# A change to a kernel

A Trainium2 kernel in raw Bass. Each change is traced through the code before it is run; then its result is given, and at the end why.

## The inputs

From the reference program:

~~~python
D_MODEL = 1024
BATCH = 1
SEQ = 1024
DEPTH = 2
GRID_W = 64
CTX_LEN = 256
EPS = 1e-6
HY_GROUPS = 4
D_HY = 256
HY_ORDER = 2
HY_BANDS = 16
HY_EMB = 1 + 2 * HY_BANDS
HY_FFN = 64
HY_DECAY_TARGET = 1e-2
HY_FAST_DECAY = 0.3
HY_SLOW_DECAY = 1.5
HY_FILTER_SCALE = 0.07
SG_GROUPS = 4
D_SG = 256
SG_GROUP_DIM = D_SG // SG_GROUPS
SG_CHUNK = 128
ATT_HEADS = 4
QK_DIM = 64
V_DIM = 128
D_ATT = ATT_HEADS * V_DIM
ATT_BLOCK = 128
ROPE_PAIRS = QK_DIM // 4
ROPE_BASE = 10000.0
D_MIX = D_HY + D_SG + D_ATT
IN_A = 3 * D_HY
IN_B = 2 * D_SG
IN_C = 2 * ATT_HEADS * 2 * QK_DIM + D_ATT
D_IN = IN_A + IN_B + IN_C
D_FF = 2816
kernel_name = 'hybrid_hyena_gmlp_diffattn_dit_block'
~~~

The reference program's inputs, by name, type and shape:

~~~text
x: float32 [1, 1024, 1024]
c: float32 [1, 1024]
ctx: float32 [1, 256, 1024]
c_ctx: float32 [1024]
w_mod: float32 [2, 1024, 6144]
b_mod: float32 [2, 6144]
norm1_g: float32 [2, 1024]
w_in: float32 [2, 1024, 2816]
hy_conv_w: float32 [2, 3, 768]
hy_conv_b: float32 [2, 768]
hy_w1: float32 [2, 33, 64]
hy_b1: float32 [2, 64]
hy_w2: float32 [2, 64, 64]
hy_b2: float32 [2, 64]
hy_w3: float32 [2, 64, 1024]
hy_freq: float32 [2, 64]
hy_bias: float32 [2, 2, 256]
sg_ln_g: float32 [2, 4, 64]
sg_ln_b: float32 [2, 4, 64]
sg_w: float32 [2, 4, 128, 128]
sg_b: float32 [2, 4, 128]
q_norm_g: float32 [2, 64]
k_norm_g: float32 [2, 64]
lam_q1: float32 [2, 64]
lam_k1: float32 [2, 64]
lam_q2: float32 [2, 64]
lam_k2: float32 [2, 64]
subln_g: float32 [2, 128]
w_out: float32 [2, 1024, 1024]
norm2_g: float32 [2, 1024]
ffn_w_up: float32 [2, 1024, 5632]
ffn_conv_w: float32 [2, 3, 5632]
ffn_conv_b: float32 [2, 5632]
ffn_w_down: float32 [2, 2816, 1024]
~~~

## The kernel

This version passes the check below. Parts that the changes do not touch are left out, as marked.

~~~python
import math
from contextlib import ExitStack
import numpy as np
import concourse.bass as bass
from concourse import mybir
F32 = mybir.dt.float32
F32R = mybir.dt.float32r
ACT = mybir.ActivationFunctionType
ALU = mybir.AluOpType
AX = mybir.AxisListType
P = 128
D = 1024
KT = D // P
L = 1024
LC = 256
T = L + LC
TB = T // P
DEPTH = 2
EPS = 1e-6
NIN = 2816 // P
NFF = 2816 // P
HEADS = 4
Q0, K0, V0 = 10, 14, 18
CH_L = [(0, 512), (512, 512)]
CH_T = [(0, 512), (512, 512), (1024, 256)]
LAM_INIT = [0.8 - 0.6 * math.exp(-0.3 * l) for l in range(DEPTH)]
# ... lines 27 to 31 left out
COLS = {}
# ... lines 33 to 35 left out
    COLS[_n] = _at
    _at += _w
NCOL = _at
FWD_COLS = 2 * 512 + 3 * 1536
CF_COLS = 4 * 512
class Tally:
    def __init__(self, sem):
        self.sem = sem
        self.base = 0
    def at(self, n):
        return n + self.base
def dft_constants():
    r = np.arange(256)
    fwd, inv = [], []
    for f1 in (0, 4, 1, 2, 3):
        n2 = 128 if f1 in (0, 4) else 256
# ... lines 52 to 63 left out
        else:
            fwd += [c.reshape(2, P, 256), s.reshape(2, P, 256), -s.reshape(2, P, 256)]
            ct, st = 2 * c.T / 2048, 2 * s.T / 2048
# ... lines 67 to 78 left out
def filter_constants():
    f32 = np.float32
    zs, ds = [], []
    for n in (L, LC):
# ... lines 83 to 92 left out
        ds.append(np.concatenate([dec, db]))
    z = np.ascontiguousarray(np.concatenate(zs).T)
    d = np.concatenate(ds).reshape(20, P, 256).transpose(1, 0, 2).reshape(P, -1)
    return z, np.ascontiguousarray(d)
def square_constants():
    ident = np.eye(P)
    ones = np.ones((P, P))
    blk = np.kron(np.eye(2), np.ones((64, 64)))
# ... lines 101 to 106 left out
    return np.concatenate([ident, ones, blk, rot], axis=1).astype(np.float32)
def rope_constants():
    inv = (10000.0 ** (-np.arange(16, dtype=np.float32) / 16)).astype(np.float32)
    t = np.arange(L)
# ... lines 111 to 114 left out
class Core:
    def __init__(self, nc, dram, ctx):
        self.nc, self.dram, self.ctx = nc, dram, ctx
        self.tallies = {}
# ... lines 119 to 133 stand in the diff
    def tally(self, name):
        if name not in self.tallies:
            self.tallies[name] = Tally(self.ctx.enter_context(self.nc.semaphore(name)))
        return self.tallies[name]
def load_phase(k):
    nc, xT, ps = k.nc, k.xT, k.psum
    s_const, s_row = k.tally("const_in"), [k.tally("row_in0"), k.tally("row_in1")]
    s_tr, s_ev = k.tally("load_turned"), k.tally("load_kept")
    with k.sbuf("rows", [P, 2, D], F32) as rows, nc.Block() as block:
        @block.sync
        def _(sp):
            sp.dma_start(k.sq[:, :, :], k.dram["squares"].rearrange("p (a b) -> p a b", a=4)).then_inc(s_const.sem, 16)
            sp.dma_start(k.cT[:, :], k.dram["ccols"]).then_inc(s_const.sem, 16)
            for b in range(TB):
                if b >= 2:
                    sp.wait_ge(s_tr.sem, s_tr.at(b - 1))
                src = k.dram["x"][b * P:(b + 1) * P, :] if b < 8 else k.dram["ctx"][(b - 8) * P:(b - 7) * P, :]
# ... lines 151 to 169 left out
                                ).then_inc(s_ev.sem, 1)
    s_const.base += 32
    s_tr.base += TB
# ... lines 173 to 240 stand in the diff
        self.banks, self.sq, self.rms, self.xh, self.slots = banks, sq, rms, xh, xh.shape[1]
        names = ("norm_sq", "norm_sum", "norm_rms", "norm_rinv", "norm_xr", "norm_h", "norm_hi", "norm_lo")
        self.s_sq, self.s_sum, self.s_rms, self.s_rinv, self.s_xr, self.s_h, self.s_hi, self.s_lo = (k.tally(x) for x in names)
    def scalar(self, act):
        k, n, xT, chunks = self.k, self.n, self.k.xT, self.chunks
        for c, (t0, w) in enumerate(chunks):
            for j in range(KT):
# ... lines 248 to 250 left out
                act.activation(self.sq[:, m % 2, :w], xT[:, j, t0:t0 + w], ACT.Square).then_inc(self.s_sq.sem, 1)
            act.wait_ge(self.s_sum.sem, self.s_sum.at(KT * (c + 1)))
            act.activation(self.rms[:, c, :w], self.banks[c][:, :w], ACT.Sqrt, bias=k.eps[:, 0:1], scale=1.0 / D
                           ).then_inc(self.s_rms.sem, 1)
        for c, (t0, w) in enumerate(chunks):
            a = 0 if t0 < L else 1
            for j in range(KT):
# ... lines 258 to 260 left out
                act.activation(x, x, ACT.Identity, bias=k.mod[:, 24 * n + j, a:a + 1], scale=k.scale[:, n, j, a:a + 1]
# ... lines 262 to 264 left out
    def tensor(self, pe):
        for c, (t0, w) in enumerate(self.chunks):
            for j in range(KT):
                pe.wait_ge(self.s_sq.sem, self.s_sq.at(c * KT + j + 1))
                pe.matmul(self.banks[c][:, :w], self.k.ones, self.sq[:, (c * KT + j) % 2, :w], start=j == 0,
                          stop=j == KT - 1).then_inc(self.s_sum.sem, 1)
    def chunk_ready(self, pe, c):
        pe.wait_ge(self.s_lo.sem, self.s_lo.at(KT * (c + 1)))
    def vector(self, dve):
        xT, ahead = self.k.xT, self.slots - 1
        def low(m):
            (t0, w), j = self.chunks[m // KT], m % KT
            dve.wait_ge(self.s_hi.sem, self.s_hi.at(m + 1))
            dve.tensor_tensor(self.hl[:, j, t0:t0 + w], self.xh[:, m % self.slots, :w],
                              self.hh[:, j, t0:t0 + w].bitcast(F32), ALU.subtract).then_inc(self.s_lo.sem, 1)
        for c, (t0, w) in enumerate(self.chunks):
            dve.wait_ge(self.s_rms.sem, self.s_rms.at(c + 1))
            dve.reciprocal(self.rms[:, c, :w], self.rms[:, c, :w]).then_inc(self.s_rinv.sem, 1)
            dve.wait_ge(self.s_rinv.sem, self.s_rinv.at(c + 1))
            for j in range(KT):
                m = c * KT + j
                if m >= self.slots:
                    dve.wait_ge(self.s_lo.sem, self.s_lo.at(m - self.slots + 1))
                dve.tensor_tensor(self.xh[:, m % self.slots, :w], xT[:, j, t0:t0 + w], self.rms[:, c, :w], ALU.mult
                                  ).then_inc(self.s_xr.sem, 1)
                if m >= ahead:
                    low(m - ahead)
        M = KT * len(self.chunks)
        for m in range(M - ahead, M):
            low(m)
    def done(self):
        m = KT * len(self.chunks)
        for s in (self.s_sq, self.s_sum, self.s_xr, self.s_h, self.s_hi, self.s_lo):
            s.base += m
        for s in (self.s_rms, self.s_rinv):
            s.base += len(self.chunks)
# ... lines 301 to 326 left out
def is_first(i):
    return isinstance(i, int) and i == 0
def out_projection_phase(k, l, chunks, hh, hl):
    nc, xT, ps = k.nc, k.xT, k.psum
    wv = k.dram["w_out"][l].rearrange("(k p) n -> p k n", p=P)
    W = chunks[-1][0] + chunks[-1][1]
    s_w = [k.tally("w_in0"), k.tally("w_in1")]
    s_hi, s_lo, s_mm, s_ev = k.tally("w_hi"), k.tally("w_lo"), k.tally("tile_done"), k.tally("tile_kept")
# ... lines 335 to 340 stand in the diff
        def _(sp):
            def fetch(i, s):
# ... lines 343 to 348 stand in the diff
            def split(i, s):
                act.wait_ge(s_w[s].sem, s_w[s].at(i * 16 + 16))
                if not is_first(i):
                    act.wait_ge(s_mm.sem, s_mm.at(i * 2 + s - 1))
# ... lines 353 to 355 left out
        def _(dve):
            def split(i, s):
                dve.wait_ge(s_hi.sem, s_hi.at(i * 2 + s + 1))
# ... lines 359 to 364 stand in the diff
                    gate = k.mod[:, bass.ds(i * 2 + (s + 16), 1), a]
# ... lines 366 to 377 stand in the diff
                                            hh[:, kk, t0:t0 + w], hl[:, kk, t0:t0 + w], kk == 0, kk == KT - 1)
                last.then_inc(s_mm.sem, 1)
            in_pairs(pe, KT, products)
    for s in (s_hi, s_lo, s_mm, s_ev):
# ... lines 382 to 387 stand in the diff
    first = CH_T if both else CH_L
    segs = [(0, Q0, first, None), (Q0, HEADS, first, "qn"), (K0, HEADS, CH_T, "kn"), (V0, HEADS, CH_T, None)]
    width = lambda seg: seg[2][-1][0] + seg[2][-1][1]
    s_w = [k.tally("w_in0"), k.tally("w_in1")]
    s_hi, s_lo, s_mm, s_ev = k.tally("w_hi"), k.tally("w_lo"), k.tally("tile_done"), k.tally("tile_kept")
    s_out = [k.tally("tile_out0"), k.tally("tile_out1")]
    s_xout, s_rope = k.tally("x_out"), k.tally("rope_in")
    s_sq, s_sum, s_rms, s_rinv, s_n, s_cos, s_rot, s_sin, s_fin = (k.tally(x) for x in (
        "qk_sq", "qk_sum", "qk_rms", "qk_rinv", "qk_normed", "qk_cos", "qk_rot", "qk_sin", "qk_done"))
# ... lines 397 to 406 stand in the diff
            for g, seg in enumerate(segs):
                pairs = seg[1] // 2
                def pair(i, last=False):
# ... lines 410 to 413 left out
                    elif g + 1 < len(segs):
                        ahead(g + 1, 0, 0)
                    body(g, i, 1)
                pair(0)
                if pairs > 2:
                    with eng.Fori(1, pairs - 1) as i:
                        pair(i)
                pair(pairs - 1, True)
# ... lines 422 to 427 stand in the diff
        @block.sync
        def _(sp):
            def fetch(g, i, s):
                n = number(g, i, s)
# ... lines 432 to 437 stand in the diff
            tiles(sp, fetch, none)
            sp.wait_ge(s_xout.sem, s_xout.at(16))
        @block.gpsimd
        def _(pool):
            pool.wait_ge(s_rope.sem, s_rope.at(16))
            def store(g, i, s):
                n, W = number(g, i, s), width(segs[g])
                if segs[g][3]:
                    pool.wait_ge(s_n.sem, s_n.at(n - Q0 + 1))
                    if not (segs[g][3] == "qn" and is_first(i) and s == 0):
                        pool.wait_ge(s_fin.sem, s_fin.at(n - Q0))
                    pool.tensor_tensor(cosb[:, :], st[:, s, 0:L], rope[:, 0, :], ALU.mult).then_inc(s_cos.sem, 1)
# ... lines 450 to 452 left out
                pool.dma_start(k.dram["p_mid"][bass.ds(n * P, P), 0:W], st[:, s, 0:W]).then_inc(s_out[s].sem, 16)
# ... lines 454 to 457 left out
        def _(act):
            def split(g, i, s):
                n = number(g, i, s)
                act.wait_ge(s_w[s].sem, s_w[s].at(i * 16 + (16 + 8 * segs[g][0])))
                if not opening(g, i):
                    act.wait_ge(s_mm.sem, s_mm.at(n - 1))
                act.activation(wh[:, s, :, :], wr[:, s, :, :], ACT.Copy).then_inc(s_hi.sem, 1)
# ... lines 465 to 470 stand in the diff
                if segs[g][3]:
                    m = n - Q0
                    act.wait_ge(s_ev.sem, s_ev.at(n + 1))
                    if not (segs[g][3] == "qn" and is_first(i) and s == 0):
                        act.wait_ge(s_fin.sem, s_fin.at(m))
                    act.activation(sq[:, 0:W], st[:, s, 0:W], ACT.Square).then_inc(s_sq.sem, 1)
                    act.wait_ge(s_sum.sem, s_sum.at(m + 1))
                    act.activation(rms[:, 0:W], acc[s][:, 0:W], ACT.Sqrt, bias=k.eps[:, 0:1], scale=1.0 / 64
                                   ).then_inc(s_rms.sem, 1)
            split(0, 0, 0)
            norm.scalar(act)
            tiles(act, split, keep)
        @block.vector
        def _(dve):
            def split(g, i, s):
                n = number(g, i, s)
                dve.wait_ge(s_hi.sem, s_hi.at(n + 1))
                dve.tensor_tensor(wl[:, s, :, :], wr[:, s, :, :], wh[:, s, :, :].bitcast(F32), ALU.subtract
# ... lines 489 to 494 stand in the diff
                dve.wait_ge(s_rms.sem, s_rms.at(m + 1))
                dve.reciprocal(rms[:, 0:W], rms[:, 0:W]).then_inc(s_rinv.sem, 1)
                dve.wait_ge(s_rinv.sem, s_rinv.at(m + 1))
                dve.scalar_tensor_tensor(st[:, s, 0:W], st[:, s, 0:W], k.cols[:, COLS[name]:COLS[name] + 1], rms[:, 0:W],
                                         ALU.mult, ALU.mult).then_inc(s_n.sem, 1)
                dve.wait_ge(s_rot.sem, s_rot.at(m + 1))
                dve.tensor_tensor(sq[:, 0:L], acc[s][:, 0:L], rope[:, 1, :], ALU.mult).then_inc(s_sin.sem, 1)
                dve.wait_ge(s_sin.sem, s_sin.at(m + 1))
                dve.wait_ge(s_cos.sem, s_cos.at(m + 1))
                dve.tensor_tensor(st[:, s, 0:L], cosb[:, :], sq[:, 0:L], ALU.add).then_inc(s_fin.sem, 1)
            split(0, 0, 0)
# ... lines 506 to 511 stand in the diff
                n, chunks, m = number(g, i, s), segs[g][2], number(g, i, s) - Q0 - 1
                head_before = before(g, i, s)[3] and not (g == 0)
                pe.wait_ge(s_lo.sem, s_lo.at(n + 1))
                if not opening(g, i):
# ... lines 516 to 519 left out
                for c, (t0, w) in enumerate(chunks):
                    if opening(g, i) and s == 0:
                        norm.chunk_ready(pe, c)
                    for kk in range(KT):
                        last = three_passes(pe, acc[s][:, t0:t0 + w], wh[:, s, kk, :], wl[:, s, kk, :],
# ... lines 525 to 530 stand in the diff
                            last = pe.matmul(acc[1 - s][:, u0:u0 + v], k.blk, sq[:, u0:u0 + v], start=True, stop=True)
                        last.then_inc(s_sum.sem, 1)
                    if head_before and c == 1:
                        pe.wait_ge(s_n.sem, s_n.at(m + 1))
                        for u0, v in CH_L:
                            last = pe.matmul(acc[1 - s][:, u0:u0 + v], k.rot, st[:, 1 - s, u0:u0 + v], start=True, stop=True)
                        last.then_inc(s_rot.sem, 1)
# ... lines 538 to 543 stand in the diff
        s.base += 16 * (NIN // 2)
    for s in (s_sq, s_sum, s_rms, s_rinv, s_n, s_cos, s_rot, s_sin, s_fin):
        s.base += 8
    s_xout.base += 16
    s_rope.base += 16
def split_phase(k, W, hh, hl):
    nc = k.nc
    s_in, s_hi, s_lo = [k.tally("mix_in0"), k.tally("mix_in1")], k.tally("mix_hi"), k.tally("mix_lo")
    s_x = k.tally("x_in")
    with k.sbuf("mixraw", [P, 2, T], F32) as raw, nc.Block() as block:
        @block.sync
        def _(sp):
            sp.dma_start(k.xT[:, :, 0:W], k.dram["x_mid"].rearrange("(j p) t -> p j t", p=P)[:, :, 0:W]
                         ).then_inc(s_x.sem, 16)
            for j in range(KT):
                if j >= 2:
                    sp.wait_ge(s_lo.sem, s_lo.at(j - 1))
                sp.dma_start(raw[:, j % 2, 0:W], k.dram["m_mid"][j * P:(j + 1) * P, 0:W]).then_inc(s_in[j % 2].sem, 16)
# ... lines 562 to 568 left out
        def _(dve):
            for j in range(KT):
                dve.wait_ge(s_hi.sem, s_hi.at(j + 1))
                dve.tensor_tensor(hl[:, j, 0:W], raw[:, j % 2, 0:W], hh[:, j, 0:W].bitcast(F32), ALU.subtract
                                  ).then_inc(s_lo.sem, 1)
# ... lines 574 to 578 left out
def ffn_phase(k, l, chunks, hh, hl):
    nc, xT, ps = k.nc, k.xT, k.psum
    W = chunks[-1][0] + chunks[-1][1]
    NG, NCH = NFF // 2, len(chunks)
    up = k.dram["ffn_w_up"][l].rearrange("(k p) n -> p k n", p=P)
    down = k.dram["ffn_w_down"][l].rearrange("(k p) n -> p k n", p=P)
    s_w = [k.tally("w_in0"), k.tally("w_in1")]
    s_hi, s_lo, s_mm = k.tally("w_hi"), k.tally("w_lo"), k.tally("tile_done")
    s_mid, s_left, s_conv, s_silu = (k.tally(x) for x in ("conv_mid", "conv_left", "conv_done", "gate_silu"))
# ... lines 588 to 591 left out
    with ExitStack() as ctx:
        sb = lambda name, shape, dt=F32: ctx.enter_context(k.sbuf(name, shape, dt))
# ... lines 594 to 598 left out
        norm = Norm(k, 1, chunks, hh, hl, [ps[:, 1536 + 512 * c:2048 + 512 * c] for c in range(3)],
                    room[:, 0:1024].rearrange("p (a t) -> p a t", a=2), room[:, 1024:2560].rearrange("p (a t) -> p a t", a=3),
                    dr[:, :, :, :].rearrange("p (a b) c d -> p a (b c d)", a=2))
        block = ctx.enter_context(nc.Block())
# ... lines 603 to 618 left out
        def _(sp):
            def fetch_up(g, i):
                if not (is_first(g) and i < 2):
                    sp.wait_ge(s_lo.sem, s_lo.at(g * 4 + i - 1))
                col = (g * 2 + (i // 2 + (i % 2) * NFF)) * P
                sp.dma_start(wr[:, i % 2, :, :], up[:, :, bass.ds(col, P)]).then_inc(s_w[i % 2].sem, 16)
# ... lines 625 to 630 left out
            def turn(g, par, last):
                if isinstance(g, int) and g == 1:
                    sp.wait_ge(norm.s_lo.sem, norm.s_lo.at(KT * NCH))
# ... lines 634 to 645 left out
        def _(act):
            def split_up(g, i):
                act.wait_ge(s_w[i % 2].sem, s_w[i % 2].at(g * 32 + 16 * (i // 2 + 1)))
                if not (is_first(g) and i < 2):
                    act.wait_ge(s_mm.sem, s_mm.at(g * 4 + i - 1))
# ... lines 651 to 657 left out
            def conv(g, i, par):
                act.wait_ge(s_mm.sem, s_mm.at(g * 4 + i + 1))
# ... lines 660 to 662 left out
                act.activation(cc[:, i % 2, 0:W], acc[i % 2], ACT.Identity, bias=vec("fcb", 0, g, i),
                               scale=vec("fcw", 1, g, i)).then_inc(s_mid.sem, 1)
                if i % 2 == 0:
                    act.wait_ge(s_conv.sem, s_conv.at(g * 4 + i + 1))
                    act.activation(cc[:, 0, 0:W], cc[:, 0, 0:W], ACT.Silu).then_inc(s_silu.sem, 1)
# ... lines 668 to 689 left out
        def _(dve):
            def split_up(g, i):
                dve.wait_ge(s_hi.sem, s_hi.at(g * 4 + i + 1))
                dve.tensor_tensor(wl[:, i % 2, :, :], wr[:, i % 2, :, :], wh[:, i % 2, :, :].bitcast(F32), ALU.subtract
                                  ).then_inc(s_lo.sem, 1)
            def split_down(g, i):
                for o in (2 * i, 2 * i + 1):
                    dve.wait_ge(s_dh.sem, s_dh.at(g * 8 + o + 1))
                    dve.tensor_tensor(dl[:, o % 4, :, :], dr[:, o % 4, :, :], dh[:, o % 4, :, :].bitcast(F32),
                                      ALU.subtract).then_inc(s_dl.sem, 1)
# ... lines 700 to 707 left out
            def conv(g, i, par):
# ... lines 709 to 719 left out
                if i % 2:
                    dve.wait_ge(s_conv.sem, s_conv.at(g * 4 + i + 1))
                    dve.wait_ge(s_silu.sem, s_silu.at(g * 2 + i // 2 + 1))
                    dve.tensor_tensor(cc[:, 1, 0:W], cc[:, 0, 0:W], cc[:, 1, 0:W], ALU.mult).then_inc(s_f.sem, 1)
                    dve.wait_ge(s_fh.sem, s_fh.at(g * 2 + i // 2 + 1))
                    dve.tensor_tensor(fl[:, par, i // 2, 0:W], cc[:, 1, 0:W],
                                      fh[:, par, i // 2, 0:W].bitcast(F32), ALU.subtract).then_inc(s_fl.sem, 1)
# ... lines 727 to 748 left out
        def _(pe):
# ... lines 750 to 762 left out
            def turn(g, par, last):
                for i in range(4):
                    pe.wait_ge(s_lo.sem, s_lo.at(g * 4 + i + 1))
# ... lines 766 to 773 left out
                    ins.then_inc(s_mm.sem, 1)
# ... lines 775 to 811 left out
    base, kts = 1024 + 1536 * f, range(2)
# ... lines 813 to 816 left out
class Chain:
    def __init__(self, eng, tally):
        self.eng, self.tally, self.n = eng, tally, 0
# ... lines 820 to 826 left out
    nc, ps = k.nc, k.psum
# ... lines 828 to 884 left out
def filter_phase(k, l, both, kc):
    nc, ps = k.nc, k.psum
    NB = 20 if both else 16
    N = NB * P
    s_in, s_mm, s_sin, s_blk = k.tally("fil_in"), k.tally("fil_mm"), k.tally("fil_sin"), k.tally("fil_block")
    s_dve = k.tally("fil_step")
    with ExitStack() as ctx:
        sb = lambda name, shape, dt=F32: ctx.enter_context(k.sbuf(name, shape, dt))
# ... lines 893 to 896 left out
        block = ctx.enter_context(nc.Block())
# ... lines 898 to 979 left out
    nc, ps = k.nc, k.psum
# ... lines 981 to 1035 left out
def longconv_phase(k, main, o, sig, gate, fw, iv, ka, kb, k0, result):
    nc, ps = k.nc, k.psum
    NF, NV = (8, 8) if main else (2, 1)
    steps = 32 if main else 1
# ... lines 1040 to 1161 left out
def hyena_phases(k, l, both):
    with ExitStack() as ctx:
        sb = lambda name, shape, dt=F32: ctx.enter_context(k.sbuf(name, shape, dt))
# ... lines 1165 to 1190 left out
def gating_phase(k, l, both):
    nc, ps = k.nc, k.psum
    W, NB = (T, TB) if both else (L, 8)
    s_in, s_w, s_gelu, s_tr, s_ev = [k.tally(f"sg_in{i}") for i in range(4)], k.tally("sgw_in"), k.tally("sg_gelu"), \
        k.tally("sg_turned"), k.tally("sg_kept")
    s_dve, s_sq, s_mm, s_back, s_ok, s_out = k.tally("sg_step"), k.tally("sg_sqrt"), k.tally("sg_mixed"), \
        k.tally("sg_back"), k.tally("sg_staged"), k.tally("sg_out")
    with ExitStack() as ctx:
        sb = lambda name, shape, dt=F32: ctx.enter_context(k.sbuf(name, shape, dt))
        pt, ut, vt = sb("sgp", [P, 4, T]), sb("sgu", [P, TB, 256]), sb("sgv", [P, TB, 256])
        wt, ln, sq = sb("sgw", [P, 4, P]), sb("sgln", [P, 2, 256]), sb("sgsq", [P, TB, 256])
        mean, var, st = sb("sgmean", [P, TB, 4]), sb("sgvar", [P, TB, 4]), sb("sgst", [P, 2, T])
        block = ctx.enter_context(nc.Block())
# ... lines 1204 to 1292 left out
def k_phase(k, both, q2, kh, kl):
    nc = k.nc
    s_q, s_in, s_hi, s_lo = k.tally("q2_in"), [k.tally("k2_in0"), k.tally("k2_in1")], k.tally("k_hi"), k.tally("k_lo")
# ... lines 1296 to 1329 left out
def v_phase(k, vh, vl):
    nc, ps = k.nc, k.psum
    s_in, s_tr, s_hi, s_lo = [k.tally("v_in0"), k.tally("v_in1")], k.tally("v_turned"), k.tally("v_hi"), k.tally("v_lo")
    with k.sbuf("vraw", [P, 2, T]) as raw, nc.Block() as block:
        @block.sync
        def _(sp):
            for h in range(HEADS):
                if h >= 2:
                    sp.wait_ge(s_tr.sem, s_tr.at(h - 1))
                sp.dma_start(raw[:, h % 2, :], k.dram["p_mid"][(V0 + h) * P:(V0 + h + 1) * P, :]).then_inc(s_in[h % 2].sem, 16)
        @block.tensor
        def _(pe):
            for h in range(HEADS):
                pe.wait_ge(s_in[h % 2].sem, s_in[h % 2].at(16 * (h // 2 + 1)))
                if h >= 2:
                    pe.wait_ge(s_lo.sem, s_lo.at(h - 1))
# ... lines 1346 to 1357 left out
        def _(dve):
            for h in range(HEADS):
                dve.wait_ge(s_hi.sem, s_hi.at(h + 1))
                dve.tensor_tensor(vl[:, :, h * P:(h + 1) * P],
                                  ps[:, (h % 2) * 2048:(h % 2) * 2048 + T].rearrange("p (b c) -> p b c", c=P),
                                  vh[:, :, h * P:(h + 1) * P].bitcast(F32), ALU.subtract).then_inc(s_lo.sem, 1)
# ... lines 1364 to 1367 left out
def attend_phase(k, q0, nq, k0, q2, kh, kl, vh, vl, oraw, ss):
    nc, ps = k.nc, k.psum
# ... lines 1370 to 1374 left out
    (s_qh, s_ql, s_sc, s_mx, s_nm, s_ex, s_rd, s_rt, s_cb, s_tr, s_hi, s_lo, s_pv, s_osq, s_ok) = (k.tally(x) for x in names)
# ... lines 1376 to 1378 left out
    with ExitStack() as ctx:
        sb = lambda name, shape, dt=F32: ctx.enter_context(k.sbuf(name, shape, dt))
# ... lines 1381 to 1385 left out
        block = ctx.enter_context(nc.Block())
        S = [ps[:, 0:NK], ps[:, 1536:1536 + NK]]
# ... lines 1388 to 1391 left out
                def at(i, h=h):
                    if isinstance(i, int) and not 0 <= h * nq + i < NU:
                        return None
                    return (h + (i == nq) - (i == -1), i % nq) if isinstance(i, int) else (h, i)
# ... lines 1396 to 1410 left out
        def _(act):
            def stage(n, unit):
# ... lines 1413 to 1422 left out
            def exp(n, c):
# ... lines 1424 to 1426 left out
                act.activation(e[:, c, 0:NK], S[c], ACT.Exp, bias=mx[:, c:c + 1], scale=0.125,
                               accum_out=den[:, bass.ds(n, 1), c]).then_inc(s_ex.sem, 1)
            def round_(n, this, before, after):
# ... lines 1430 to 1441 left out
                if past(n, 2):
# ... lines 1443 to 1445 left out
                    act.activation(junk[:, :], oraw[:, bass.ds(n - 2, 1), :].rearrange("p a c -> p (a c)"), ACT.Square,
                                   accum_out=ss[:, bass.ds(n - 2, 1)]).then_inc(s_osq.sem, 1)
# ... lines 1448 to 1453 left out
        def _(dve):
            def stage(n, unit):
# ... lines 1456 to 1458 left out
            def maximum(n, c):
# ... lines 1460 to 1462 left out
                dve.tensor_scalar(mx[:, c:c + 1], mx[:, c:c + 1], -0.125, None, ALU.mult).then_inc(s_nm.sem, 1)
            def low(n, j):
                dve.wait_ge(s_hi.sem, s_hi.at(n * NGR + j + 1))
                b0, w = groups[j][0], len(groups[j])
                dve.tensor_tensor(al[:, b0:b0 + w, :], TR[j % 2][:, 0:w * P].rearrange("p (b c) -> p b c", c=P),
                                  ah[:, b0:b0 + w, :].bitcast(F32), ALU.subtract).then_inc(s_lo.sem, 1)
            def round_(n, this, before, after):
# ... lines 1470 to 1492 left out
                if before:
                    dve.wait_ge(s_pv.sem, s_pv.at(n))
                    dve.tensor_scalar(oraw[:, bass.ds(n - 1, 1), :].rearrange("p a c -> p (a c)"), O,
                                      den[:, bass.ds(n - 1, 1), 2], None, ALU.mult).then_inc(s_ok.sem, 1)
# ... lines 1497 to 1499 left out
        def _(pe):
# ... lines 1501 to 1511 left out
            def turn_blocks(n):
                pe.wait_ge(s_cb.sem, s_cb.at(n + 1))
                for j, blocks in enumerate(groups):
                    if j >= 2:
                        pe.wait_ge(s_lo.sem, s_lo.at(n * NGR + j - 1))
                    elif j == 0 and past(n, 1):
                        pe.wait_ge(s_lo.sem, s_lo.at(n * NGR))
# ... lines 1519 to 1523 left out
            def value_product(n, h):
                if past(n, 1):
                    pe.wait_ge(s_ok.sem, s_ok.at(n))
                for j, blocks in enumerate(groups):
                    if j or NGR == 1:
                        pe.wait_ge(s_lo.sem, s_lo.at(n * NGR + j + 1))
                    else:
                        pe.wait_ge(s_lo.sem, s_lo.at(n * NGR + 2))
# ... lines 1532 to 1550 left out
def head_out_phase(k, l, q0, nq, oraw, ss):
    nc, ps = k.nc, k.psum
# ... lines 1553 to 1555 left out
    with k.sbuf("host", [P, HEADS, nq * P]) as st, k.sbuf("hogain", [P, 1]) as gain, nc.Block() as block:
        @block.scalar
        def _(act):
            act.activation(ss[:, 0:NU], ss[:, 0:NU], ACT.Sqrt, bias=k.eps[:, 0:1], scale=1.0 / P).then_inc(s_sq.sem, 1)
# ... lines 1560 to 1591 left out
def attention_phases(k, l, both):
    with ExitStack() as ctx:
        sb = lambda name, shape, dt=F32: ctx.enter_context(k.sbuf(name, shape, dt))
# ... lines 1595 to 1603 left out
def store_phase(k, out):
    nc, xT, ps = k.nc, k.xT, k.psum
    s_tr, s_ev, s_out = k.tally("load_turned"), k.tally("load_kept"), [k.tally("out_store0"), k.tally("out_store1")]
    with k.sbuf("orows", [P, 2, D], F32) as rows, nc.Block() as block:
# ... lines 1608 to 1629 left out
                sp.wait_ge(s.sem, s.at(16 * 4))
def build(nc, dram, out):
    with ExitStack() as ctx:
# ... lines 1633 to 1638 stand in the diff
            chunks = CH_T if both else CH_L
            hyena_phases(k, l, both)
            gating_phase(k, l, both)
            attention_phases(k, l, both)
            with k.sbuf("xT", [P, KT, T]) as k.xT:
                with k.sbuf("gh", [P, KT, T], F32R) as hh, k.sbuf("gl", [P, KT, T], F32R) as hl:
                    split_phase(k, chunks[-1][0] + chunks[-1][1], hh, hl)
                    out_projection_phase(k, l, chunks, hh, hl)
                    ffn_phase(k, l, chunks, hh, hl)
                if both:
                    in_projection(k, l + 1)
# ... lines 1650 to 1656 stand in the diff
def kernel(**inputs):
    import concourse.bacc as bacc
    from concourse.bass_utils import run_bass_kernel_spmd as run
    nc = bacc.Bacc("TRN2", target_bir_lowering=False, num_devices=1, dynamic_dma_scratch_size=8192)
    A = {n: np.asarray(a) for n, a in inputs.items()}
    dep = DEPTH
# ... lines 1663 to 1666 left out
    cols = np.concatenate([
# ... lines 1668 to 1672 left out
    assert cols.shape == (dep, P, NCOL)
# ... lines 1674 to 1676 left out
    arrays = {
        "x": A["x"][0], "ctx": A["ctx"][0], "w_mod": A["w_mod"], "w_in": A["w_in"], "w_out": A["w_out"],
        "ffn_w_up": A["ffn_w_up"], "ffn_w_down": A["ffn_w_down"], "cols": cols,
# ... lines 1680 to 1685 left out
    feed, dram = {}, {}
    for name, a in arrays.items():
        a = np.ascontiguousarray(a)
        feed["in_" + name] = a
        dram[name] = nc.dram_tensor("in_" + name, a.shape, mybir.dt.from_np(a.dtype), kind="ExternalInput").ap()
    kind = "ExternalOutput" if DEBUG else "Internal"
    dram["p_mid"] = nc.dram_tensor("p_mid", (NIN * P, T), F32, kind=kind).ap()
    dram["x_mid"] = nc.dram_tensor("x_mid", (KT * P, T), F32, kind="Internal").ap()
    dram["m_mid"] = nc.dram_tensor("m_mid", (KT * P, T), F32, kind=kind).ap()
# ... lines 1695 to 1698 left out
~~~

## The check

Each version is built for the chip and then run in the instruction-level simulator with its race detector on. The run must end, and the outputs must be finite and agree with the reference within bounds. A version can fail by a data race, a semaphore race, a deadlock, NaN or inf, wrong values, a read of memory that it has not written, or a refusal by the build. The simulator fills memory that was never written with NaN and refuses most reads of bytes that still belong to an earlier tile.

## Change 1, to the kernel above

~~~diff
--- before.py
+++ after.py
@@ -119,15 +119,16 @@
         self.uses = 0
         res = lambda name, shape, dt=F32: ctx.enter_context(nc.sbuf_tensor(name, shape, dt))
         self.sq = res("square", [P, 4, P])
-        self.cols = res("cols", [P, NCOL])
         self.cT = res("cT", [P, 16])
-        self.mod = res("mod", [P, 48, 2])
-        self.scale = res("scale", [P, 2, KT, 2])
-        self.neglam = res("neglam", [P, 1])
+        self.csilu = res("csilu", [P, KT, 2])
+        self.layers = [(res(f"cols{l}", [P, NCOL]), res(f"mod{l}", [P, 48, 2]), res(f"scale{l}", [P, 2, KT, 2]),
+                        res(f"neglam{l}", [P, 1])) for l in range(DEPTH)]
         self.eps = res("eps", [P, 1])
         self.psum = ctx.enter_context(nc.psum_tensor("banks", [P, 4096], F32))
         self.ident, self.ones = self.sq[:, 0, :], self.sq[:, 1, :]
         self.blk, self.rot = self.sq[:, 2, :], self.sq[:, 3, :]
+    def enter_layer(self, l):
+        self.cols, self.mod, self.scale, self.neglam = self.layers[l]
     def sbuf(self, name, shape, dt=F32):
         self.uses += 1
         return self.nc.sbuf_tensor(f"{name}_{self.uses}", shape, dt)
@@ -173,68 +174,112 @@
     s_ev.base += TB
     for s in s_row:
         s.base += 16 * TB // 2
-def mod_phase(k, l):
+def norm_scales(dve, k, l, n, s_mod):
+    cols, mod, scale, _ = k.layers[l]
+    name = ("n1", "n2")[n]
+    for a in range(2):
+        dve.scalar_tensor_tensor(scale[:, n, :, a], mod[:, 8 + 24 * n:16 + 24 * n, a], 1.0,
+                                 cols[:, COLS[name]:COLS[name] + 8], ALU.add, ALU.mult).then_inc(s_mod.sem, 1)
+def mod_phase(k):
     nc, ps = k.nc, k.psum
-    G, NG, NS = 4, 12, 4
-    wm = k.dram["w_mod"][l].rearrange("(k p) n -> p k n", p=P)
-    s_cols, s_w = k.tally("cols_in"), [k.tally(f"modw_in{i}") for i in range(NS)]
+    G, NG = 4, 4
+    wm = k.dram["w_mod"][0].rearrange("(k p) n -> p k n", p=P)
+    s_cols, s_w = k.tally("cols_in"), [k.tally(f"modw_in{g}") for g in range(NG)]
     s_silu, s_mm, s_prod = k.tally("c_silu"), k.tally("mod_done"), k.tally("lam_prod")
     s_lsum, s_lexp, s_mod, s_lam = k.tally("lam_sum"), k.tally("lam_exp"), k.tally("mod_kept"), k.tally("lam_step")
-    with k.sbuf("wmod", [P, NS, KT, G * P], F32) as w, k.sbuf("csilu", [P, KT, 2], F32) as cs, \
-            k.sbuf("lamv", [P, 4], F32) as lv, nc.Block() as block:
+    with k.sbuf("wmod", [P, NG, KT, G * P], F32) as w, k.sbuf("lamv", [P, 2, DEPTH, 2], F32) as lv, nc.Block() as block:
         @block.sync
         def _(sp):
-            sp.dma_start(k.cols[:, :], k.dram["cols"][l]).then_inc(s_cols.sem, 16)
-            for g in range(0, NG, 2):
-                if g >= NS:
-                    sp.wait_ge(s_mm.sem, s_mm.at(g - NS + 1))
-                sp.dma_start(w[:, g % NS, :, :], wm[:, :, g * G * P:(g + 1) * G * P]).then_inc(s_w[g % NS].sem, 16)
+            for l in range(DEPTH):
+                sp.dma_start(k.layers[l][0][:, :], k.dram["cols"][l]).then_inc(s_cols.sem, 16)
+            for g in range(NG):
+                sp.dma_start(w[:, g, :, :], wm[:, :, g * G * P:(g + 1) * G * P]).then_inc(s_w[g].sem, 16)
         @block.scalar
         def _(act):
-            act.activation(cs[:, :, :], k.cT[:, :].rearrange("p (a k) -> p k a", a=2), ACT.Silu).then_inc(s_silu.sem, 1)
-            for g in range(1, NG, 2):
-                if g >= NS:
-                    act.wait_ge(s_mm.sem, s_mm.at(g - NS + 1))
-                act.dma_start(w[:, g % NS, :, :], wm[:, :, g * G * P:(g + 1) * G * P]).then_inc(s_w[g % NS].sem, 16)
+            act.activation(k.csilu[:, :, :], k.cT[:, :].rearrange("p (a k) -> p k a", a=2), ACT.Silu).then_inc(s_silu.sem, 1)
             act.wait_ge(s_lsum.sem, s_lsum.at(1))
-            act.activation(lv[:, 2:4], ps[:, 512:514], ACT.Exp).then_inc(s_lexp.sem, 1)
+            act.activation(lv[:, 1, :, :], ps[:, 512:512 + 2 * DEPTH].rearrange("p (l i) -> p l i", i=2), ACT.Exp
+                           ).then_inc(s_lexp.sem, 1)
         @block.tensor
         def _(pe):
             pe.wait_ge(s_silu.sem, s_silu.at(1))
-            pe.wait_ge(s_prod.sem, s_prod.at(1))
-            pe.matmul(ps[:, 512:514], k.ones, lv[:, 0:2], start=True, stop=True).then_inc(s_lsum.sem, 1)
+            pe.wait_ge(s_prod.sem, s_prod.at(DEPTH))
+            pe.matmul(ps[:, 512:512 + 2 * DEPTH], k.ones, lv[:, 0, :, :].rearrange("p l i -> p (l i)"), start=True, stop=True
+                      ).then_inc(s_lsum.sem, 1)
             for g in range(NG):
-                pe.wait_ge(s_w[g % NS].sem, s_w[g % NS].at(16 * (g // NS + 1)))
+                pe.wait_ge(s_w[g].sem, s_w[g].at(16))
                 for j in range(G):
                     o = 2 * (g * G + j)
                     for kk in range(KT):
-                        last = pe.matmul(ps[:, o:o + 2], w[:, g % NS, kk, j * P:(j + 1) * P], cs[:, kk, :],
+                        last = pe.matmul(ps[:, o:o + 2], w[:, g, kk, j * P:(j + 1) * P], k.csilu[:, kk, :],
                                          start=kk == 0, stop=kk == KT - 1)
                 last.then_inc(s_mm.sem, 1)
         @block.vector
         def _(dve):
-            c = k.cols
-            la = COLS["lam"]
-            dve.wait_ge(s_cols.sem, s_cols.at(16))
-            dve.tensor_tensor(lv[:, 0:2], c[:, la:la + 4:2], c[:, la + 1:la + 4:2], ALU.mult).then_inc(s_prod.sem, 1)
+            la, bm = COLS["lam"], COLS["bmod"]
+            dve.wait_ge(s_cols.sem, s_cols.at(16 * DEPTH))
+            for l in range(DEPTH):
+                c = k.layers[l][0]
+                dve.tensor_tensor(lv[:, 0, l, :], c[:, la:la + 4:2], c[:, la + 1:la + 4:2], ALU.mult).then_inc(s_prod.sem, 1)
             dve.wait_ge(s_lexp.sem, s_lexp.at(1))
-            dve.tensor_tensor(k.neglam[:, :], lv[:, 3:4], lv[:, 2:3], ALU.subtract).then_inc(s_lam.sem, 1)
-            dve.wait_ge(s_lam.sem, s_lam.at(1))
-            dve.tensor_scalar(k.neglam[:, :], k.neglam[:, :], -LAM_INIT[l], None, ALU.add).then_inc(s_lam.sem, 1)
+            for l in range(DEPTH):
+                neglam = k.layers[l][3]
+                dve.tensor_tensor(neglam[:, :], lv[:, 1, l, 1:2], lv[:, 1, l, 0:1], ALU.subtract).then_inc(s_lam.sem, 1)
+                dve.wait_ge(s_lam.sem, s_lam.at(2 * l + 1))
+                dve.tensor_scalar(neglam[:, :], neglam[:, :], -LAM_INIT[l], None, ALU.add).then_inc(s_lam.sem, 1)
             dve.wait_ge(s_mm.sem, s_mm.at(NG))
+            cols, mod = k.layers[0][0:2]
             for a in range(2):
-                last = dve.tensor_tensor(k.mod[:, :, a], ps[:, a:96:2], c[:, COLS["bmod"]:COLS["bmod"] + 48], ALU.add)
-                last.then_inc(s_mod.sem, 1)
+                dve.tensor_tensor(mod[:, 0:16, a], ps[:, a:32:2], cols[:, bm:bm + 16], ALU.add).then_inc(s_mod.sem, 1)
             dve.wait_ge(s_mod.sem, s_mod.at(2))
-            for n, name in enumerate(("n1", "n2")):
-                for a in range(2):
-                    dve.scalar_tensor_tensor(k.scale[:, n, :, a], k.mod[:, 8 + 24 * n:16 + 24 * n, a], 1.0,
-                                             c[:, COLS[name]:COLS[name] + 8], ALU.add, ALU.mult).then_inc(s_mod.sem, 1)
-    s_cols.base += 16
+            norm_scales(dve, k, 0, 0, s_mod)
+    s_cols.base += 16 * DEPTH
     for s in s_w:
-        s.base += 16 * NG // NS
-    for s, n in ((s_silu, 1), (s_mm, NG), (s_prod, 1), (s_lsum, 1), (s_lexp, 1), (s_mod, 6), (s_lam, 2)):
+        s.base += 16
+    for s, n in ((s_silu, 1), (s_mm, NG), (s_prod, DEPTH), (s_lsum, 1), (s_lexp, 1), (s_mod, 4), (s_lam, 2 * DEPTH)):
         s.base += n
+class Modulation:
+    def __init__(self, k, l, j0, steps, w):
+        self.k, self.l, self.j0, self.steps, self.w = k, l, j0, steps, w
+        self.s_w = [k.tally("modw_pair0"), k.tally("modw_pair1")]
+        self.s_mm, self.s_kept, self.s_scale = k.tally("mod_pair"), k.tally("mod_pair_kept"), k.tally("mod_kept")
+        self.banks = [k.psum[:, 1536:1540], k.psum[:, 3584:3588]]
+        self.wm = k.dram["w_mod"][l].rearrange("(k p) n -> p k n", p=P)
+    def has(self, pair):
+        return not isinstance(pair, int) or pair * 2 < self.steps
+    def fetch(self, sp, pair, s):
+        if self.has(pair):
+            if not is_first(pair):
+                sp.wait_ge(self.s_mm.sem, self.s_mm.at(pair * 2 + s - 1))
+            sp.dma_start(self.w[:, s, :, :], self.wm[:, :, bass.ds(pair * (4 * P) + (2 * s + self.j0) * P, 2 * P)]
+                         ).then_inc(self.s_w[s].sem, 16)
+    def tensor(self, pe, pair, s):
+        if self.has(pair):
+            pe.wait_ge(self.s_w[s].sem, self.s_w[s].at(pair * 16 + 16))
+            if not is_first(pair):
+                pe.wait_ge(self.s_kept.sem, self.s_kept.at(pair * 2 + s - 1))
+            for j in range(2):
+                for kk in range(KT):
+                    last = pe.matmul(self.banks[s][:, 2 * j:2 * j + 2], self.w[:, s, kk, j * P:(j + 1) * P],
+                                     self.k.csilu[:, kk, :], start=kk == 0, stop=kk == KT - 1)
+            last.then_inc(self.s_mm.sem, 1)
+    def vector(self, dve, pair, s):
+        if self.has(pair):
+            cols, mod = self.k.layers[self.l][0:2]
+            at = pair * 4 + (2 * s + self.j0)
+            dve.wait_ge(self.s_mm.sem, self.s_mm.at(pair * 2 + s + 1))
+            dve.tensor_tensor(mod[:, bass.ds(at, 2), :], self.banks[s].rearrange("p (j a) -> p j a", a=2),
+                              cols[:, bass.ds(at + COLS["bmod"], 2)].unsqueeze(2).to_broadcast([P, 2, 2]), ALU.add
+                              ).then_inc(self.s_kept.sem, 1)
+    def scales(self, dve, n):
+        dve.wait_ge(self.s_kept.sem, self.s_kept.at(self.steps))
+        norm_scales(dve, self.k, self.l, n, self.s_scale)
+    def done(self):
+        self.s_mm.base += self.steps
+        self.s_kept.base += self.steps
+        self.s_scale.base += 2
+        for s in self.s_w:
+            s.base += 8 * self.steps
 class Norm:
     def __init__(self, k, n, chunks, hh, hl, banks, sq, rms, xh):
         self.k, self.n, self.chunks, self.hh, self.hl = k, n, chunks, hh, hl
@@ -335,6 +380,7 @@
     with ExitStack() as ctx:
         sb = lambda name, shape, dt=F32: ctx.enter_context(k.sbuf(name, shape, dt))
         wr, wh, wl = sb("wraw", [P, 2, KT, P]), sb("whi", [P, 2, KT, P], F32R), sb("wlo", [P, 2, KT, P], F32R)
+        adaln = Modulation(k, l + 1, 0, KT, sb("wmodpair", [P, 2, KT, 2 * P])) if l + 1 < DEPTH else None
         block = ctx.enter_context(nc.Block())
         acc = [ps[:, 0:W], ps[:, 2048:2048 + W]]
         @block.sync
@@ -343,6 +389,8 @@
                 if not is_first(i):
                     sp.wait_ge(s_lo.sem, s_lo.at(i * 2 + s - 1))
                 sp.dma_start(wr[:, s, :, :], wv[:, :, bass.ds((i * 2 + s) * P, P)]).then_inc(s_w[s].sem, 16)
+                if adaln:
+                    adaln.fetch(sp, i, s)
             in_pairs(sp, KT, fetch)
         @block.scalar
         def _(act):
@@ -359,6 +407,8 @@
                 dve.tensor_tensor(wl[:, s, :, :], wr[:, s, :, :], wh[:, s, :, :].bitcast(F32), ALU.subtract
                                   ).then_inc(s_lo.sem, 1)
             def add(i, s):
+                if adaln:
+                    adaln.vector(dve, i, s)
                 dve.wait_ge(s_mm.sem, s_mm.at(i * 2 + s + 1))
                 for t0, t1, a in [(0, L, 0), (L, T, 1)][:2 if W > L else 1]:
                     x = xT[:, bass.ds(i * 2 + s, 1), t0:t1].rearrange("p a t -> p (a t)")
@@ -366,12 +416,16 @@
                     last = dve.scalar_tensor_tensor(x, acc[s][:, t0:t1], gate, x, ALU.mult, ALU.add)
                 last.then_inc(s_ev.sem, 1)
             staggered(dve, KT, split, add)
+            if adaln:
+                adaln.scales(dve, 0)
         @block.tensor
         def _(pe):
             def products(i, s):
                 pe.wait_ge(s_lo.sem, s_lo.at(i * 2 + s + 1))
                 if not is_first(i):
                     pe.wait_ge(s_ev.sem, s_ev.at(i * 2 + s - 1))
+                if adaln:
+                    adaln.tensor(pe, i, s)
                 for t0, w in chunks:
                     for kk in range(KT):
                         last = three_passes(pe, acc[s][:, t0:t0 + w], wh[:, s, kk, :], wl[:, s, kk, :],
@@ -382,6 +436,8 @@
         s.base += KT
     for s in s_w:
         s.base += 16 * (KT // 2)
+    if adaln:
+        adaln.done()
 def in_projection_phase(k, l, both, hh, hl):
     nc, xT, ps = k.nc, k.xT, k.psum
     wv = k.dram["w_in"][l].rearrange("(k p) n -> p k n", p=P)
@@ -397,10 +453,12 @@
     with ExitStack() as ctx:
         sb = lambda name, shape, dt=F32: ctx.enter_context(k.sbuf(name, shape, dt))
         wr, wh, wl = sb("wraw", [P, 2, KT, P]), sb("whi", [P, 2, KT, P], F32R), sb("wlo", [P, 2, KT, P], F32R)
-        st, sq, rms, cosb, rope = sb("stage", [P, 2, T]), sb("qsq", [P, T]), sb("qrms", [P, T]), sb("qcos", [P, L]), \
-            sb("rope", [P, 2, L])
+        st, head, cosb, rope = sb("stage", [P, 2, T]), sb("headwork", [P, 2 * T]), sb("qcos", [P, L]), sb("rope", [P, 2, L])
+        sq, rms = head[:, 0:T], head[:, T:2 * T]
         norm = Norm(k, 0, CH_T, hh, hl, [ps[:, 2048 + 512 * c:2560 + 512 * c] for c in range(3)],
-                    sb("nsq", [P, 2, 512]), sb("nrms", [P, 3, 512]), sb("nxh", [P, 4, 512]))
+                    head[:, 0:1024].rearrange("p (a t) -> p a t", a=2), head[:, 1024:2560].rearrange("p (a t) -> p a t", a=3),
+                    st[:, :, :].rearrange("p a t -> p (a t)")[:, 0:2048].rearrange("p (a t) -> p a t", a=4))
+        adaln = Modulation(k, l, 16, 16, sb("wmodpair", [P, 2, KT, 2 * P]))
         block = ctx.enter_context(nc.Block())
         acc = [ps[:, 0:T], ps[:, 2048:2048 + T]]
         def tiles(eng, ahead, body):
@@ -422,6 +480,7 @@
         def none(g, i, s):
             pass
         number = lambda g, i, s: i * 2 + (s + segs[g][0])
+        pair_of = lambda g, i: i + segs[g][0] // 2 if segs[g][0] else i
         opening = lambda g, i: g == 0 and is_first(i)
         before = lambda g, i, s: segs[g - 1] if s == 0 and is_first(i) and g else segs[g]
         two_back = lambda g, i: segs[g - 1] if is_first(i) and g else segs[g]
@@ -432,6 +491,7 @@
                 if not opening(g, i):
                     sp.wait_ge(s_lo.sem, s_lo.at(n - 1))
                 sp.dma_start(wr[:, s, :, :], wv[:, :, bass.ds(n * P, P)]).then_inc(s_w[s].sem, 16)
+                adaln.fetch(sp, pair_of(g, i), s)
             fetch(0, 0, 0)
             sp.dma_start(rope[:, :, :], k.dram["rope"].rearrange("p (a t) -> p a t", a=2)).then_inc(s_rope.sem, 16)
             sp.dma_start(k.dram["x_mid"].rearrange("(j p) t -> p j t", p=P), xT[:, :, :]).then_inc(s_xout.sem, 16)
@@ -465,6 +525,8 @@
             def keep(g, i, s):
                 n, W = number(g, i, s), width(segs[g])
                 act.wait_ge(s_mm.sem, s_mm.at(n + 1))
+                if opening(g, i) and s == 0:
+                    act.wait_ge(norm.s_lo.sem, norm.s_lo.at(KT * len(CH_T)))
                 if not opening(g, i):
                     act.wait_ge(s_out[s].sem, s_out[s].at(i * 16 + 8 * segs[g][0]))
                 act.activation(st[:, s, 0:W], acc[s][:, 0:W], ACT.Copy).then_inc(s_ev.sem, 1)
@@ -489,6 +551,7 @@
                                   ).then_inc(s_lo.sem, 1)
             def turn(g, i, s):
                 n, W, name = number(g, i, s), width(segs[g]), segs[g][3]
+                adaln.vector(dve, pair_of(g, i), s)
                 if not name:
                     return
                 m = n - Q0
@@ -506,6 +569,7 @@
             norm.vector(dve)
             dve.wait_ge(s_rope.sem, s_rope.at(16))
             tiles(dve, split, turn)
+            adaln.scales(dve, 1)
         @block.tensor
         def _(pe):
             def products(g, i, s):
@@ -525,6 +589,8 @@
                                             hh[:, kk, t0:t0 + w], hl[:, kk, t0:t0 + w], kk == 0, kk == KT - 1)
                     if c == len(chunks) - 1:
                         last.then_inc(s_mm.sem, 1)
+                    if c == 0:
+                        adaln.tensor(pe, pair_of(g, i), s)
                     if head_before and c == 0:
                         pe.wait_ge(s_sq.sem, s_sq.at(m + 1))
                         for u0, v in before(g, i, s)[2]:
@@ -538,6 +604,7 @@
             norm.tensor(pe)
             tiles(pe, none, products)
     norm.done()
+    adaln.done()
     for s in (s_hi, s_lo, s_mm, s_ev):
         s.base += NIN
     for s in s_w + s_out:
@@ -1633,6 +1700,7 @@
         k = Core(nc, dram, ctx)
         with k.sbuf("xT", [P, KT, T]) as k.xT:
             load_phase(k)
+            mod_phase(k)
             in_projection(k, 0)
         for l in range(DEPTH):
             both = l < DEPTH - 1
@@ -1650,7 +1718,7 @@
                 else:
                     store_phase(k, out)
 def in_projection(k, l):
-    mod_phase(k, l)
+    k.enter_layer(l)
     with k.sbuf("hh", [P, KT, T], F32R) as hh, k.sbuf("hl", [P, KT, T], F32R) as hl:
         in_projection_phase(k, l, l < DEPTH - 1, hh, hl)
 DEBUG = False
~~~

### Trace

1. Hunks in order.
- `Core`: two `cols`/`mod`/`scale`/`neglam` sets in `layers`, a resident `csilu`, and `enter_layer`.
- `mod_phase`: runs once; lambda for both layers, 16 modulation columns of layer 0, four `wmod` slots.
- New `Modulation`: banks at 1536 and 3584, semaphores `modw_pair0/1`, `mod_pair`, `mod_pair_kept`, shared `mod_kept`.
- `out_projection_phase`: 8 steps for layer l+1, columns 0 to 15, buffer `wmodpair`.
- `in_projection_phase`: 16 steps for layer l, columns 16 to 47; `sq`, `rms` and the norm's scratch now alias `head` and `st`; one added wait in `keep`.
- `build`/`in_projection`: `mod_phase(k)` once, then `enter_layer(l)`.

2. `mod_phase` columns. G=4, NG=4 gives 16 columns, `o` from 0 to 30, and the vector reads `ps[:, a:32:2]`, 16 values for `mod[:, 0:16, a]`. `s_mm.at(NG)` waits for all four groups. Each weight slot is loaded once, so no reuse wait is needed. `s_mod` gets 2 and then 2 from `norm_scales`; the base moves by 4. `s_cols` gets two DMAs of 16 and only the total 32 is awaited, the full count that the Trainium skill's DMA page requires.

3. Lambda. `s_prod.at(DEPTH)` is 2, with one increment per layer. The matmul writes `ps[:, 512:516]`, bank 1, while the later matmuls write bank 0, so ScalarE's Exp read meets no TensorE write in its bank. For l=0 the wait is 1, for l=1 it is 3: increments 1, 2, 3, 4 fit, and the base moves by 4.

4. Do the new banks collide with anything? Fp32 offset 1536 is bank 3 and 3584 is bank 7. `acc` spans 0 to 1279 (banks 0-2) and 2048 to 3327 (banks 4-6); the norm takes banks 4-6. So both banks are private in these phases. VectorE reads bank 3 for step n while TensorE may already write step n+1, in bank 7. Step n+2 returns to bank 3 and waits `s_kept.at(pair * 2 + s - 1)`: for pair 1, s 0 that is 1, the keep of step 0; for pair 7, s 1 it is 14, the keep of step 13. No PSUM overlap remains.

5. Within a step, j=0 runs 8 matmuls to columns 0-1, then j=1 begins with `start`. By the PSUM page that clears the bank's bits, not its data. The j=0 group is already complete, so its sums survive. TensorE's insertion after chunk 0 sits between accumulation groups, in another bank.

6. Weight slots. `fetch` waits `s_mm.at(pair * 2 + s - 1)`: pair 1, s 0 waits for 1 (step 0 multiplied); pair 3, s 1 for 6 (step 5). The product waits `pair * 16 + 16` on the slot's own semaphore. A second DMA on that semaphore starts only after the product that awaited the first, so partial counts cannot mix. `done` adds 8*steps: 64 for 8 steps, 128 for 16; both match steps/2 transfers of 16.

7. Does every engine agree which pairs exist? In the input projection the segments have 5, 2, 2, 2 pairs. Only segment 0 uses `Fori(1, 4)`, so symbolic pairs are 1 to 3 and an expression `i+1` reaches 4; `has` returns True rightly. `pair_of` gives 5, 6 for g=1, 7, 8 for g=2, 9, 10 for g=3, all integers; `pair * 2 < 16` admits up to 7. All three engines use the same test. In the output projection there are 4 pairs and 8 steps, all admitted. The bodies of `in_pairs` and `staggered` are left out.

8. Addresses. Pair 7, s 1, j0 16: column 28+18=46, width 2, ending at 47; DRAM end is 48*128=6144. Output projection: pair 3, s 1 gives 14 and 15. `mod[:, ds, :]` is [P,2,2], the bank viewed `(j a)` is [P,2,2], matching the matmul's `2 * j` columns, and the bias is broadcast over a. One input is PSUM and the other SBUF, within the one-PSUM-input rule, with an fp32 SBUF result.

9. Can the added waits close a cycle? VectorE's `turn(n)` first waits for product step n, issued by TensorE after chunk 0 of tile n. That tile needs the split of n, which VectorE issued earlier (`split(0,0,0)` first, then `ahead` before `body`). TensorE at tile n+1 needs keep n-1, the first act of `turn(n-1)`. The rest of `turn(n-1)` needs head work in tile n, whose modulation step needs only keep n-2. SyncE's fetch n needs step n-2, at tile n-2, whose weights were fetched earlier. All dependencies run backwards. In the output projection `add(n)` first consumes step n, which TensorE issues before tile n's products; its own needs are keep n-2 and a fetch already queued. No cycle.

10. Aliasing of `xh` on `st`. The four slots occupy 2048 of 2560 elements, crossing into slot 1 of `st`. The first ScalarE write to `st` is `keep(0,0,0)`, which now waits `norm.s_lo.at(KT * len(CH_T))`, 24. That is the last VectorE subtraction reading `xh`; it follows every `s_hi` and every normalising multiply. Later keeps come after it in ScalarE's order. GpSimd's arithmetic on `st` waits for `s_n`, later still; its remaining store waits are left out.

11. Aliasing in `head`. Norm squares take 0-1023 and norm rms 1024-2559; head squares take 0-1279 and head rms 1280-2559. The first head Square is tile 10, behind that same wait of 24: the rms readers are done, and the squares were consumed before `s_sum` allowed the rms. During the norm itself the two regions are disjoint. The norm's total never falls short: three chunks of 8, each subtraction incrementing once, and `done` advances the base only after the block is traced.

12. Layer selection. `enter_layer(0)` precedes layer 0's phases; layer 1 is entered only after `ffn_phase` of layer 0. During `out_projection_phase(0)` the gate reads `k.mod` of layer 0, while `adaln` writes `layers[1]`, a different tensor. Layer 1 then has columns 0-15 and `scale` n=0 before its norm. Columns 16-47 and `scale` n=1 come in its input projection, ahead of gates 16-23 and the FFN's use. `scales` waits for all kept steps (8 or 16) before reading `mod`. With l=1, `adaln` is None and every use is guarded.

13. During the input projection ScalarE reads `mod` columns 0-7 and VectorE writes 16-47: disjoint bytes. `s_scale` shares `mod_kept`, adding 2 each time, and its base moves by 2; no later wait counts differently.

14. Space. The input projection drops 18432 bytes of norm scratch and gains 16384. The output projection gains 16384 on 122880+24576 bytes, comfortably below the trn2 figure. Resident growth is one more `cols` and about 600 bytes; NCOL and the totals of the Hyena phases are left out, and the growth is small.

15. Weighing. The riskiest access is ScalarE's first write of `st` over `xh`, closed by `act.wait_ge(norm.s_lo.sem, norm.s_lo.at(KT * len(CH_T)))`. Bank reuse and weight-slot reuse close by their lag-two waits. What remains open is space in unprinted phases and the builder's handling of the dynamic broadcast operand, with nothing printed against either. The forecast is a pass.

Verdict before the run: it passes the check (chance of passing: 87 in 100).

### Result

The version passed the check.

## Why change 1 passed

A near version failed with a data race:

~~~text
RaceCondition: Single-core race (core 0)
WRITE(stage_122) without proper synchronization with prior op READ(stage_122) which is DVE instruction #1654, but this WRITE is only synchronized with DVE instructions through #1653.
Prior Instruction I-14316 : DVE TensorTensor wait:S[norm_hi]>=69 out=[dt.float32r@hl_118_set+6144:[[10240, 128], [1, 256]]] in=[dt.float32@stage_122_set:[[2560, 128], [1, 256]], dt.float32@hh_117_set+6144:[[10240, 128], [1, 256]]] op=AluOpType.subtract  update:S[norm_lo]++1
[cut]
~~~

From that version to this one:

~~~diff
--- before.py
+++ after.py
@@ -526,4 +526,6 @@
                 n, W = number(g, i, s), width(segs[g])
                 act.wait_ge(s_mm.sem, s_mm.at(n + 1))
+                if opening(g, i) and s == 0:
+                    act.wait_ge(norm.s_lo.sem, norm.s_lo.at(KT * len(CH_T)))
                 if not opening(g, i):
                     act.wait_ge(s_out[s].sem, s_out[s].at(i * 16 + 8 * segs[g][0]))
~~~

The easiest break is the norm's `xh` now lying in `st`. In layer 1 `both` is false, so `first` is `CH_L` and the opening tile has two chunks. `norm.chunk_ready(pe, c)` then asks only for 16 of the norm's 24 subtractions, so `s_mm.at(n + 1)` does not cover chunk 2, whose subtractions still read `st`. Before the change `nxh` was its own buffer.

The line that closes it is `act.wait_ge(norm.s_lo.sem, norm.s_lo.at(KT * len(CH_T)))`, a wait for all 24, ahead of ScalarE's first `Copy` into `st`.

The near version lacks only that wait. The message names the prior read: the subtraction with `norm_hi>=69`. With base 48 (two norms of 24) that is m = 20, chunk 2, j = 4, matching `hl_118_set+6144` (4*1280 + 1024), in `xh` slot 0. The write is not named; it is likely `keep(0, 0, 0)`. DVE #1653 would then be the multiply for m = 23, the last one ScalarE's norm work consumes, and `low(20)` is issued right after it, as #1654. The rule comes from the code's aliasing and the message.

On a chip. No chip run of this version is shown, and a pass in the simulator leaves that open.

The trace in hindsight. The forecast was right. Step 10 decided it, naming the wait of 24 in `keep` as what separates `xh` from `st`; step 15 chose the same line. Step 10 does not show why the tile's own waits fall short: layer 1's opening tile has two chunks and covers only 16 subtractions. Steps 7 and 9 lean on the partly unprinted `tiles`, and on `in_pairs` and `staggered`; step 10 leaves the store's other waits open; step 14 leaves the Hyena totals open. The pass settles for this checker the two doubts of step 15: space, and the dynamic broadcast operand.

To carry over. When scratch is aliased onto a buffer that a later stage writes, check that the first write waits for the scratch's last reader in every variant of the phase, including a layer whose opening tile covers fewer chunks.
